# A change to a kernel

A Trainium2 kernel in raw Bass. Each change is traced through the code before it is run; then its result is given, and at the end why.

## The inputs

From the reference program:

~~~python
D_MODEL = 1024
BATCH = 1
SEQ = 512
DEPTH = 1
D_MIX = D_MODEL
HGRN_W = D_MIX // 2
CONV_W = D_MIX - HGRN_W
HGRN_HEADS = 4
HGRN_DV = HGRN_W // HGRN_HEADS
HGRN_DK = 128
HGRN_F = HGRN_HEADS * HGRN_DK
CONV_GROUPS = 8
CONV_K = 3
CHUNK = 64
MEM_LEN = 256
MEM_HEADS = 4
MEM_HD = D_MODEL // MEM_HEADS
D_FF = int(math.ceil(8 * D_MODEL / 3 / 256) * 256)
EPS = 1e-6
IN_COLS = 3 * HGRN_F // HGRN_F * 0 + HGRN_F + HGRN_F + HGRN_W + HGRN_W + 3 * CONV_W
MOBA_HEADS = 8
MOBA_HEAD_DIM = 64
MOBA_BLOCK = 256
MOBA_TOPK = 3
MOBA_Q_CHUNK = 16
MOBA_WIDTH = MOBA_HEADS * MOBA_HEAD_DIM
DIFF_HEADS = 4
DIFF_HEAD_DIM = 64
DIFF_Q_BLOCK = 128
DIFF_WIDTH = DIFF_HEADS * 2 * DIFF_HEAD_DIM
N_BRANCHES = 2
IN_COLS_2 = 3 * MOBA_WIDTH + 3 * DIFF_WIDTH + N_BRANCHES * D_MODEL
D_FF_2 = -(-8 * D_MODEL // (3 * 256)) * 256
NORM_EPS = 1e-6
SUBLN_EPS = 1e-5
ALIBI_MAX_BIAS = 8.0
NEG = -1e30
_drawn_inputs = setup_inputs
def setup_inputs(seed=0):
    out = dict(first_inputs(seed))
    for name, value in second_inputs(seed + 1).items():
        if name != "x":
            out[name + "_2"] = value
    return out
def setup_inputs(seed=0):
    import zlib
    import numpy as np
    out = dict(_drawn_inputs(seed))
    spreads = {}
    factors = {'ffn1_norm': 3.141,
     'lb_param': 8.0,
     'hgrn_out_norm': 5.346,
     'xattn_norm': 8.0,
     'mem_norm': 8.0,
     'ffn2_norm': 5.593,
     'lam_q1_2': 4.186,
     'lam_k1_2': 3.546}
    for name, (base, spread) in spreads.items():
        noise = np.random.default_rng([zlib.crc32(name.encode()), seed]).standard_normal(out[name].shape)
        drawn = base * np.exp(spread * noise) if base else spread * noise
        out[name] = __import__('jax').numpy.asarray(drawn.astype(out[name].dtype))
    for name, factor in factors.items():
        out[name] = (out[name] * factor).astype(out[name].dtype)
    return out
~~~

## The kernel

This version passes the check below. Parts that the changes do not touch are left out, as marked.

~~~python
import math
from contextlib import ExitStack
import concourse.bass as bass
from concourse import mybir
F32 = mybir.dt.float32
F32R = mybir.dt.float32r
I32 = mybir.dt.int32
ACT = mybir.ActivationFunctionType
ALU = mybir.AluOpType
AX_X = mybir.AxisListType.X
P = 128
T = 512
# ... lines 13 to 17 left out
FC = FF // P
# ... lines 19 to 27 left out
W = 2048
# ... lines 29 to 35 left out
GATE_UNITS, DOWN_UNITS = FC, FC // 2
FFN_UNITS = GATE_UNITS + DOWN_UNITS
# ... lines 38 to 51 left out
U_FFN3 = U_OUT2 + SQUARE_UNITS
UNITS = U_FFN3 + FFN_UNITS
# ... lines 54 to 84 left out
def two_blocks(nc, a, out):
    with ExitStack() as ctx:
        def sem(name):
            return ctx.enter_context(nc.semaphore(name))
# ... lines 89 to 97 left out
        whi = [sb(f"w_hi{s}", [P, W], F32R) for s in range(2)]
        wlo = [sb(f"w_lo{s}", [P, W], F32R) for s in range(2)]
# ... lines 100 to 117 left out
        small = sb("small", [P, 80], F32)
# ... lines 119 to 123 left out
        KB = 1024
# ... lines 125 to 153 left out
        vmh = at("mem_v_hi", [P, 2, D], F32R, arena + 8 * KB)
        vml = at("mem_v_lo", [P, 2, D], F32R, arena)
        qx = at("att_q", [P, C, T], F32, arena + 24 * KB)
        px = at("att_p", [P, TT, MEM], F32, arena + 40 * KB)
        qxl = at("att_q_lo", [P, C, T], F32R, arena + 24 * KB)
        qxh = at("att_q_hi", [P, C, T], F32R, arena + 73 * KB)
        pth = at("att_pt_hi", [P, 2, T], F32R, arena + 44 * KB)
        ptl = at("att_pt_lo", [P, 2, T], F32R, arena + 89 * KB)
        ga = at("gate_a", [P, C, T], F32, arena)
        mq = at("moba_q", [P, HEADS, T], F32, arena + 16 * KB)
        dq = at("diff_q", [P, HEADS, T], F32, arena + 24 * KB)
        dk = at("diff_k", [P, HEADS, T], F32, arena + 32 * KB)
        dv = at("diff_v", [P, TT, T], F32, arena + 40 * KB)
        mk = at("moba_k", [P, HEADS, T], F32, arena + 48 * KB)
        kdh = at("map_kk_hi", [P, T], F32R, arena + 92 * KB)
        qst = at("map_q_hi_lo", [P, T], F32R, arena + 94 * KB)
        mv = at("moba_v", [P, TT, T], F32, arena + 56 * KB)
        gb = at("gate_b", [P, C, T], F32, arena + 48 * KB)
        mhi = at("merged_hi", [P, C, T], F32R, arena + 16 * KB)
        mlo = at("merged_lo", [P, C, T], F32R, arena + 32 * KB)
        pm = [at(f"map_p{s}", [P, 1280], F32, arena + (64 + 5 * s) * KB) for s in range(2)]
        ptm = at("map_pt", [P, 1280], F32, arena + 74 * KB)
        dist = at("distance", [P, T], F32, arena + 79 * KB)
        bias = [at(f"alibi{s}", [P, T], F32, arena + (81 + 2 * s) * KB) for s in range(2)]
        ysq = at("diff_y_sq", [P, T], F32, arena + 85 * KB)
        lastsq = at("last_squares", [P, C, T], F32, arena + 64 * KB)
        yrstd = at("diff_y_rstd", [P, T], F32, arena + 87 * KB)
        stat = at("map_stats", [P, 2, 4, 4], F32, arena + 89 * KB)
        lamv = at("lam_vectors", [P, 4, 64], F32, arena + 90 * KB)
        lams = at("lam_tmp", [P, 64], F32, arena + 91 * KB)
        assert arena_size >= 96 * KB
        def gain(name, c):
            return gains[:, GAIN_AT[name] + c:GAIN_AT[name] + c + 1]
        LB, LBE, OMLB, SUBG = 0, 24, 8, 12
        NLAM, LSUM, LEXP = 13, 16, 18
        SS, RT3 = 32, 44
        GG, RTOK, PG, XSQ = 48, 56, 64, 72
# ... lines 191 to 196 stand in the diff
        first_hi, first_lo = sem("first_hi"), sem("first_lo")
        first_sq, first_diag = sem("first_sq"), sem("first_diag")
        gain1_loaded, gains_loaded, taps_loaded = sem("gain1_loaded"), sem("gains_loaded"), sem("taps_loaded")
        gain1_t, gain1_ready = sem("gain1_t"), sem("gain1_ready")
        mem_loaded, lam_loaded, stored = sem("mem_loaded"), sem("lam_loaded"), sem("stored")
        ident_steps, dist_steps = sem("ident_steps"), sem("dist_steps")
        gains_t, gains_ready, small_steps, lb_exp = sem("gains_t"), sem("gains_ready"), sem("small_steps"), sem("lb_exp")
        mask_iota, mask_steps = sem("mask_iota"), sem("mask_steps")
        x_turned, x_ready = sem("x_turned"), sem("x_ready")
        sq_ready, sq_added, sq_summed = sem("sq_ready"), sem("sq_added"), sem("sq_summed")
        ln_done, rstd_ready, final_steps = sem("ln_done"), sem("rstd_ready"), sem("final_steps")
        rstd_turned, rtok_ready = sem("rstd_turned"), sem("rtok_ready")
        n_hi_ready, n_ready, n_used = sem("n_hi_ready"), sem("n_ready"), sem("n_used")
        scaled, half_done = sem("scaled"), sem("half_done")
        gu_scaled, silu_ready, h_product = sem("gu_scaled"), sem("silu_ready"), sem("h_product")
        h_hi_ready, h_ready, down_done = sem("h_hi_ready"), sem("h_ready"), sem("down_done")
        m1_act, m1_dve, m1_fn = sem("m1_act"), sem("m1_dve"), sem("m1_fn")
        q_scaled, f_steps, logf_ready = sem("q_scaled"), sem("f_steps"), sem("logf_ready")
        conv_pad, conv_steps = sem("conv_pad"), sem("conv_steps")
        mem_turned, memt_ready, memsq_ready, mem_summed = sem("mem_turned"), sem("memt_ready"), sem("memsq_ready"), sem("mem_summed")
        mem_rstd, mem_scaled, mem_hi_ready, mem_ready = sem("mem_rstd"), sem("mem_scaled"), sem("mem_hi_ready"), sem("mem_ready")
        sums_ready, decay_ready, qk_ready, qk_used = sem("sums_ready"), sem("decay_ready"), sem("qk_ready"), sem("qk_used")
        diag_done = sem("diag_done")
        s32_steps, scores_dve, scores_act = sem("s32_steps"), sem("scores_dve"), sem("scores_act")
        o_done, o_copied, o_summed, o_rstd, y_steps = sem("o_done"), sem("o_copied"), sem("o_summed"), sem("o_rstd"), sem("y_steps")
        y1_hi, y1_ready, pt_zero = sem("y1_hi"), sem("y1_ready"), sem("pt_zero")
        qx_ready, sx_done, mx_ready, px_ready, px_norm = sem("qx_ready"), sem("sx_done"), sem("mx_ready"), sem("px_ready"), sem("px_norm")
        px_inv = sem("px_inv")
        tx_done, ptx_ready, ax_done, ax_read, ax_hi, ax_ready = sem("tx_done"), sem("ptx_ready"), sem("ax_done"), sem("ax_read"), sem("ax_hi"), sem("ax_ready")
        qx_scaled, qx_hi, km_hi, km_ready = sem("qx_scaled"), sem("qx_hi"), sem("km_hi"), sem("km_ready")
        vm_hi, vm_ready, ptx_hi = sem("vm_hi"), sem("vm_ready"), sem("ptx_hi")
        pair_loaded = [sem("pair_loaded0"), sem("pair_loaded1")]
        pair_hi, pair_ready = sem("pair_hi"), sem("pair_ready")
        v_done = sem("v_done")
        m2_act, m2_dve, m2_tanh = sem("m2_act"), sem("m2_dve"), sem("m2_tanh")
        lam_steps, lam_exp, bias_ready = sem("lam_steps"), sem("lam_exp"), sem("bias_ready")
        map_scores, map_max, map_neg, map_exp = sem("map_scores"), sem("map_max"), sem("map_neg"), sem("map_exp")
# ... lines 234 to 263 left out
        def _(sp):
            def slot_free(par, half):
                sp.wait_ge(w_lo_ready, 2 * half + par - 1)
# ... lines 267 to 287 left out
            def load_ffn(base, gate, up, down):
# ... lines 289 to 300 left out
                with sp.Fori(1, GATE_UNITS // 2) as i:
                    for j in range(2):
                        gate_up((base + j) % 2, i + (base + j) // 2, 2 * i + j, True)
                b = base + GATE_UNITS
                with sp.Fori(0, DOWN_UNITS // 2) as i:
                    for j in range(2):
                        down_pair((b + j) % 2, i + (b + j) // 2, 2 * i + j)
                u = b + DOWN_UNITS - 1
                down_pair(u % 2, u // 2, DOWN_UNITS - 1)
# ... lines 310 to 367 left out
            load_ffn(U_FFN3, a["w_gate_2"][0], a["w_up_2"][0], a["w_down_2"][0])
            ov = out.rearrange("b (i p) d -> p (b i) d", p=P)
            sp.wait_ge(unit_done, U_FFN3 + GATE_UNITS)
# ... lines 371 to 377 left out
        def _(pool):
# ... lines 379 to 384 left out
            def add_squares(g, chunks=range(1, C)):
                for c in chunks:
# ... lines 387 to 390 left out
                    pool.tensor_tensor(sumsq[:, :], sumsq[:, :], sq[n % 2][:, :], ALU.add).then_inc(sq_added, 1)
            def hgrn_sums(h):
# ... lines 393 to 395 left out
                pool.memset(suf, 0.0).then_inc(sums_ready, 1)
                pool.wait_ge(logf_ready, h + 1)
                for l in range(LEVELS - 1):
                    L = 1 << l
                    n = T // (2 * L)
                    whole_odd = pairs(pre, L, 1)[:, :, L - 1:L].to_broadcast([P, n, L])
                    whole_even = pairs(pre, L, 0)[:, :, L - 1:L].to_broadcast([P, n, L])
                    pool.wait_ge(decay_ready, 2 * (LEVELS * h + l) + 2)
                    pool.wait_ge(sums_ready, 17 * h + 1 + 2 * l)
                    pool.tensor_tensor(pairs(suf, L, 0), pairs(suf, L, 0), whole_odd, ALU.add).then_inc(sums_ready, 1)
                    pool.wait_ge(sums_ready, 17 * h + 2 + 2 * l)
                    pool.tensor_tensor(pairs(pre, L, 1), pairs(pre, L, 1), whole_even, ALU.add).then_inc(sums_ready, 1)
            for i in range(TT):
                pool.wait_ge(first_sq, i + 1)
                pool.tensor_scalar(sumsq[:, i * P:(i + 1) * P], ident[:, :], small[:, XSQ + i:XSQ + i + 1], None,
                                   ALU.mult).then_inc(first_diag, 1)
            add_squares(S_MIX1)
            for n in range(3):
                pool.wait_ge(memsq_ready, n + 1)
                half = 4 >> n
                pool.tensor_tensor(memsq[:, 0:half, :], memsq[:, 0:half, :], memsq[:, half:2 * half, :],
                                   ALU.add).then_inc(memsq_ready, 1)
            pool.wait_ge(mem_turned, 4)
            pool.memset(pt[:, :], 0.0).then_inc(pt_zero, 1)
            for h in range(HEADS):
                hgrn_sums(h)
            for g in (S_ATT, S_FFN2, S_FINAL):
                add_squares(g)
            pool.wait_ge(unit_done, U_MIX2)
            pool.iota(dist[:, :], [[-1, T]], base=T - P, channel_multiplier=1,
                      allow_small_or_imprecise_dtypes=True).then_inc(dist_steps, 1)
            pool.wait_ge(dist_steps, 1)
            pool.affine_select(dist[:, :], dist[:, :], [[-1, T]], ALU.is_ge, MASKED, base=T - P,
                               channel_multiplier=1).then_inc(dist_steps, 1)
            pool.wait_ge(dist_steps, 2)
            for m in range(MAPS):
                if m >= 2:
# ... lines 433 to 438 stand in the diff
                pe.matmul(acc, w_hi, x_hi, start=start, stop=False)
                pe.matmul(acc, w_hi, x_lo, start=False, stop=False)
                return pe.matmul(acc, w_lo, x_hi, start=False, stop=stop)
            def unit_split(u):
                pe.wait_ge(w_lo_ready, u + 1)
            def dense_released(u, pair, xh, xl):
                unit_split(u)
                s = u % 2
                for m in range(2):
                    for k in range(C):
                        w0 = k * 256 + m * P
                        mm = products(bank[pair + m][:, :], whi[s][:, w0:w0 + P], wlo[s][:, w0:w0 + P],
                                      xh[:, k, :], xl[:, k, :], k == 0, k == C - 1)
                        if k == C - 1 or m:
                            mm.then_inc(unit_done if m and k == C - 1 else n_used, 1)
            def dense(u, pair, xh, xl, wait_x=None, width=T, hooks=None, order=range(C), released=0):
                unit_split(u)
                s = u % 2
                for n, k in enumerate(order):
                    if wait_x is not None:
                        wait_x(k)
                    for m in range(2):
                        w0 = k * 256 + m * P
                        mm = products(bank[pair + m][:, 0:width], whi[s][:, w0:w0 + P], wlo[s][:, w0:w0 + P],
                                      xh[:, k, :], xl[:, k, :], n == 0, n == C - 1)
                    if n == C - 1:
                        mm.then_inc(unit_done, 1)
                    elif n < released:
                        mm.then_inc(n_used, 1)
                    if hooks and n in hooks:
                        hooks[n]()
            def dense_half(u, first_bank, half, xh, xl, hooks=None):
                unit_split(u)
                s = u % 2
                for m in range(2):
                    for k in range(C):
                        w0 = k * 256 + m * P
                        mm = products(bank[first_bank + m][:, HALF[0]], whi[s][:, w0:w0 + P], wlo[s][:, w0:w0 + P],
# ... lines 477 to 481 left out
            def dense_values(u, part, first_bank, xh, xl, tiles, hooks=None, free=None):
                unit_split(u)
                s = u % 2
                for i in range(tiles):
# ... lines 486 to 488 left out
                    for kk in range(4):
                        k, w0 = 4 * part + kk, slice(kk * 512, kk * 512 + 512)
                        begin, end = part == 0 and kk == 0, part == 1 and kk == 3
                        pe.matmul(acc, xh[:, k, t0], whi[s][:, w0], start=begin, stop=False)
                        pe.matmul(acc, xl[:, k, t0], whi[s][:, w0], start=False, stop=False)
                        mm = pe.matmul(acc, xh[:, k, t0], wlo[s][:, w0], start=False, stop=end)
# ... lines 495 to 518 left out
            def ffn_products(f, base, index, sums, tokens=False):
                h0 = FC * f
                def gate_up(u, j, par, jj, first, hooks=None):
                    pe.wait_ge(w_lo_ready, u + 1)
                    if not first:
                        pe.wait_ge(gu_scaled, 2 * (j + (h0 - 1)))
                    for k in range(C):
                        if first and jj == 0:
                            pe.wait_ge(n_ready, C * index + k + 1)
                        for g in range(2):
                            w0 = (g * C + k) * P
                            mm = products(bank[2 * jj + g][:, :], whi[par][:, w0:w0 + P], wlo[par][:, w0:w0 + P],
# ... lines 531 to 547 left out
                def half_units():
                    hooks = {(0, 0, 1): lambda: sum_post(1), (0, 1, 4): turn_first, (1, 1, 2): sum_last, (1, 1, 6): turn_rest}
                    for half in range(2):
                        for jj in range(2):
# ... lines 552 to 554 left out
                            for k in range(C):
                                if jj == 0:
                                    pe.wait_ge(n_ready, C * index + half_count(half, k))
                                for g in range(2):
                                    w0 = (g * C + k) * P
                                    mm = products(bank[2 * jj + g][:, HALF[half]], whi[par][:, w0:w0 + P],
                                                  wlo[par][:, w0:w0 + P], nhi[:, k, HALF[half]], nlo[:, k, HALF[half]],
# ... lines 562 to 566 left out
                if f == 0:
                    for k in range(C):
                        pe.wait_ge(n_ready, k + 1)
                        for g in range(2):
                            if k in (0, 4):
                                pe.wait_ge(*((w_lo_ready, 1) if k and g else (first_lo, k // 2 + g + 1)))
                            w0 = (g * C + k) * P
                            mm = products(bank[g][:, :], whi[0][:, w0:w0 + P], wlo[0][:, w0:w0 + P],
# ... lines 575 to 589 left out
                with pe.Fori(1, GATE_UNITS // 2) as i:
# ... lines 591 to 597 left out
                def down(u, n, par, first=False, last=False):
                    pe.wait_ge(w_lo_ready, u + 1)
                    pe.wait_ge(h_ready, 2 * n + (h0 + 2))
                    for d in ([4, 5, 6, 7, 0, 1, 2, 3] if first else range(C)):
                        if first and d == 0:
                            pe.wait_ge(gu_scaled, 2 * (h0 + FC))
                        for kk in range(2):
                            w0 = kk * D + d * P
                            xh, xl = chunk(2 * n + kk)
                            mm = products(bank[d][:, :], whi[par][:, w0:w0 + P], wlo[par][:, w0:w0 + P],
# ... lines 608 to 611 left out
                def down_tokens(u, n, par, first=False, last=False):
                    pe.wait_ge(w_lo_ready, u + 1)
# ... lines 614 to 616 left out
                    for i in ((2, 3, 0, 1) if first else range(TT)):
                        if first and i == 0:
                            pe.wait_ge(gu_scaled, 2 * (h0 + FC))
                        for halves in (((0,), (1,)) if last and i == TT - 1 else ((0, 1),)):
                            for kk in range(2):
                                xh, xl = [v[:, i * P:(i + 1) * P] for v in chunk(2 * n + kk)]
                                for x_part, w_part, begin, end in ((xh, whi, True, False), (xh, wlo, False, False),
                                                                   (xl, whi, False, True)):
# ... lines 625 to 632 left out
                b = base + GATE_UNITS
                down(b, 0, b % 2, first=True)
                if tokens:
                    for n in range(1, DOWN_UNITS - 2):
                        down(b + n, n, (b + n) % 2)
                else:
                    with pe.Fori(0, (DOWN_UNITS - 3) // 2) as i:
                        for j in range(2):
                            down(2 * i + (b + 1 + j), 2 * i + (1 + j), (b + 1 + j) % 2)
                for n in (DOWN_UNITS - 2, DOWN_UNITS - 1):
                    down(b + n, n, (b + n) % 2, last=(n == DOWN_UNITS - 1))
# ... lines 644 to 926 left out
            for j in range(BRANCH_UNITS):
# ... lines 928 to 932 left out
                for m in range(4):
# ... lines 934 to 937 left out
                    for k in range(4):
# ... lines 939 to 941 left out
                        mm = products(bank[(4 if j == 2 else 0) + m][:, :], whi[u % 2][:, w0:w0 + P], wlo[u % 2][:, w0:w0 + P],
# ... lines 943 to 964 left out
            ffn_products(2, U_FFN3, N_FFN3, S_FFN3, tokens=True)
        @block.scalar
        def _(act):
            def split(par, half, first=False):
                act.wait_ge(w_loaded[par], 32 * half + (32 if par else 0))
                if not first:
                    act.wait_ge(unit_done, 2 * half + (par - 1))
                act.copy(whi[par][:, :], raw[par][:, :]).then_inc(w_hi_ready, 1)
            def split_unit(u):
                if u < UNITS:
                    split(u % 2, u // 2, first=(u < 2))
            def square(g, c, source, w=0, scale=1.0):
# ... lines 977 to 983 left out
                act.activation(dst[:, :], source, ACT.Square, scale=scale).then_inc(sq_ready, 1)
            def feed(use, version, name, g, next_unit, released=None, last_unit=None, lag=0):
                for c in range(C + lag):
# ... lines 987 to 997 left out
                    act.activation(nhi[:, c, :], x[:, c, :], ACT.Copy, scale=gain(name, c)).then_inc(n_hi_ready, 1)
                    if c == C - 1 and not lag:
                        split_unit(next_unit)
                    if c >= lag:
                        square(g, c - lag, x[:, c - lag, :])
            def inverse_root(g, r, b=7, load=True):
                if load:
                    act.preload_act_table_set("natural_log_exp_and_others")
                act.wait_ge(sq_summed, summed_count(g))
                act.activation(sumsq[:, :], bank[b][:, :], ACT.Ln, scale=1.0 / D, bias=EPS).then_inc(ln_done, 1)
                act.wait_ge(ln_done, r + 1)
                act.activation(rstd[:, :], sumsq[:, :], ACT.Exp, scale=-0.5).then_inc(rstd_ready, 1)
            def copy_turned(i, dst):
                for half in range(2):
                    act.copy(dst[:, i % 2, T * half:T * half + T],
                             bank[4 + 2 * (i % 2) + half][:, :]).then_inc(xt_ready, 1)
            def ffn_steps(f, base):
                h0 = FC * f
                def gate_up(par, half, j, jj):
                    if not isinstance(j, int) or j:
                        split(par, half)
                    act.wait_ge(gu_scaled, 2 * j + (2 * h0 + 1))
                    act.activation(sq[jj][:, :], sq[jj][:, :], ACT.Silu).then_inc(silu_ready, 1)
                    act.wait_ge(h_product, j + (h0 + 1))
                    if isinstance(j, int):
                        dst = hhi[:, j, :]
                    else:
                        dst = hhi[:, bass.ds(j, 1), :].rearrange("p o t -> p (o t)")
                    act.copy(dst, tmp[jj][:, :]).then_inc(h_hi_ready, 1)
                b = base + 2
                if f == 2:
                    inverse_root(S_FFN3, R_FFN3, load=False)
                for j in range(2):
                    gate_up((b + j) % 2, (b + j) // 2, j, j)
                    if f == 2 and j == 1:
                        act.wait_ge(xt_turned, TT)
                        for i in (2, 3):
                            copy_turned(i, x_tok_b)
                with act.Fori(1, GATE_UNITS // 2) as i:
# ... lines 1037 to 1045 stand in the diff
            for name, rows in GAIN_ROWS:
                src = a[name]
                if len(src.shape) == 2:
                    src = src.rearrange("a d -> (a d)")
                act.dma_start(gain_rows[GAIN_AT[name]:GAIN_AT[name] + rows, :],
                              src.rearrange("(c p) -> c p", p=P)).then_inc(gain1_loaded if name == "ffn1_norm" else gains_loaded, 16)
            act.dma_start(convw[:, :, :], a["conv_w"][0].rearrange("(c p) j -> p c j", p=P)).then_inc(taps_loaded, 16)
            def first_split(half, g):
                cols = slice((C * g + 4 * half) * P, (C * g + 4 * half + 4) * P)
                act.wait_ge(first_loaded[half][g], 16)
                act.copy(whi[0][:, cols], raw[0][:, cols]).then_inc(w_hi_ready if half and g else first_hi, 1)
            def keep_x(c):
                act.wait_ge(n_ready, c + 1)
                act.copy(x[:, c, :], bank[X_BANK[c]][:, :]).then_inc(x_ready, 1)
            act.wait_ge(gain1_ready, 1)
            for half in range(2):
                if half == 0:
                    first_split(0, 0)
                for c in range(4 * half, 4 * half + 4):
                    if c in (1, 5):
                        first_split(half, 1)
                    act.wait_ge(x_turned, c + 1)
                    act.activation(nhi[:, c, :], bank[X_BANK[c]][:, :], ACT.Copy, scale=gain("ffn1_norm", c)).then_inc(n_hi_ready, 1)
                if half == 0:
                    for c in range(4):
                        keep_x(c)
                    first_split(1, 0)
            split_unit(1)
            for c in range(4, C):
                keep_x(c)
            for i in range(TT):
                for half in range(2):
                    act.wait_ge(x_loaded[half][i], 16)
                if i:
                    act.wait_ge(first_sq, i)
                act.activation(xsq[:, :], x_tok[:, i, :], ACT.Square, accum_out=small[:, XSQ + i:XSQ + i + 1]).then_inc(first_sq, 1)
            split_unit(2)
            inverse_root(S_FFN1, R_FFN1)
            act.wait_ge(small_steps, 4)
            act.activation(small[:, LBE:LBE + 8], small[:, LBE:LBE + 8], ACT.Exp).then_inc(lb_exp, 1)
# ... lines 1086 to 1109 left out
            def hgrn_values(i):
                if i < TT - 1:
                    act.wait_ge(v_done, VALUES_BEFORE["mix1"] + i + 1)
                act.activation(hv[:, i, :], bank[i][:, :], ACT.Copy, scale=small[:, RTOK + i:RTOK + i + 1]).then_inc(m1_act, 1)
            for v in range(MIX1_UNITS + SQUARE_UNITS):
# ... lines 1115 to 1119 left out
                if v == 2:
                    act.preload_act_table_set("natural_log_exp_and_others")
                    act.wait_ge(mem_summed, 1)
                    act.activation(orstd[:, 0:MEM], bank[4][:, 0:MEM], ACT.Ln, scale=1.0 / D, bias=EPS).then_inc(mem_rstd, 1)
                    act.wait_ge(mem_rstd, 1)
                    act.activation(orstd[:, 0:MEM], orstd[:, 0:MEM], ACT.Exp, scale=-0.5).then_inc(mem_rstd, 1)
# ... lines 1126 to 1144 left out
                if v == 2:
                    act.wait_ge(rstd_turned, 1)
                    act.copy(small[:, RTOK:RTOK + TT], bank[7][:, 0:TT]).then_inc(rtok_ready, 1)
# ... lines 1148 to 1175 left out
                for h in range(HEADS):
                    if v == 7 + 2 * h:
                        act.wait_ge(o_summed, h + 1)
                        act.activation(orstd[:, :], bank[6][:, :], ACT.Ln, scale=1.0 / P, bias=EPS).then_inc(o_rstd, 1)
                        act.wait_ge(o_rstd, 2 * h + 1)
                        act.activation(orstd[:, :], orstd[:, :], ACT.Exp, scale=-0.5).then_inc(o_rstd, 1)
# ... lines 1182 to 1202 left out
            def att_exp(h):
                for i in range(TT):
# ... lines 1205 to 1208 left out
                    act.activation(px[:, i, :], bank[4 + i // 2][:, (i % 2) * MEM:(i % 2) * MEM + MEM], ACT.Exp,
                                   bias=small[:, 32 + i:33 + i], accum_out=small[:, 36 + i:37 + i]).then_inc(px_ready, 1)
# ... lines 1211 to 1275 left out
            for c in range(C):
                act.wait_ge(x_ready, C * X_FFN2 + c + 1)
                act.activation(nhi[:, c, :], x[:, c, :], ACT.Copy, scale=small[:, GG + c:GG + c + 1]).then_inc(n_hi_ready, 1)
# ... lines 1279 to 1284 left out
            act.activation(sumsq[:, :], bank[6][:, :], ACT.Ln, scale=1.0 / D, bias=EPS).then_inc(ln_done, 1)
            act.wait_ge(ln_done, R_FINAL + 1)
            act.activation(sumsq[:, :], sumsq[:, :], ACT.Exp, scale=-0.5).then_inc(rstd_ready, 1)
            split_unit(U_MIX2 + 2)
            act.wait_ge(final_steps, 2)
            act.activation(rstd[:, :], rstd[:, :], ACT.Ln, scale=1.0 / D, bias=EPS).then_inc(ln_done, 1)
            act.wait_ge(ln_done, R_MIX2 + 1)
            act.activation(rstd[:, :], rstd[:, :], ACT.Exp, scale=-0.5).then_inc(rstd_ready, 1)
            def map_values(v, i):
                if i < TT - 1:
                    act.wait_ge(v_done, VALUES_BEFORE["moba" if v < 4 else "diff"] + i + 1)
                act.activation((mv if v < 4 else dv)[:, i, :], bank[i][:, :], ACT.Copy,
                               scale=small[:, RTOK + i:RTOK + i + 1]).then_inc(m2_act, 1)
# ... lines 1298 to 1329 left out
            def map_root(h):
# ... lines 1331 to 1333 left out
                act.activation(yrstd[:, :], bank[7][:, :], ACT.Ln, scale=1.0 / P, bias=EPS_SUBLN).then_inc(yb_rstd, 1)
                act.wait_ge(yb_rstd, 2 * h + 1)
                act.activation(yrstd[:, :], yrstd[:, :], ACT.Exp, scale=-0.5).then_inc(yb_rstd, 1)
# ... lines 1337 to 1340 left out
            for v in range(MIX2_UNITS + 2):
# ... lines 1342 to 1345 left out
                if v < MIX2_UNITS:
# ... lines 1347 to 1351 left out
                    if v == 3:
                        act.wait_ge(lam_steps, 2)
                        act.activation(small[:, LEXP:LEXP + 2], small[:, LSUM:LSUM + 2], ACT.Exp).then_inc(lam_exp, 1)
                    if v == 2:
                        act.wait_ge(rstd_turned, 2)
                        act.copy(small[:, RTOK:RTOK + TT], bank[5][:, 0:TT]).then_inc(rtok_ready, 1)
# ... lines 1358 to 1377 left out
                if 12 <= v < MIX2_UNITS:
                    for b in range(2):
                        g_ = (ga if v < 16 else gb)[:, 2 * (v % 4) + b, :]
                        act.wait_ge(m2_dve, 16 + 2 * (v - 12) + b + 1)
                        act.activation(g_, g_, ACT.Tanh, scale=0.5).then_inc(m2_tanh, 1)
# ... lines 1383 to 1399 left out
            def post_chunk(c, half=None):
# ... lines 1401 to 1412 left out
                act.activation(dst, bank[b][:, src], ACT.Square, scale=0.5).then_inc(sq_ready, 1)
                act.activation(ypost[:, c, cols], bank[b][:, src], ACT.Copy, scale=small[:, PG + c:PG + c + 1]).then_inc(ypost_ready, 1)
            def post_root(half):
                cols = HALF[half]
                act.wait_ge(sq_summed, summed_count(S_POST2) + half)
                act.activation(sumsq[:, cols], bank[4 * half][:, HALF[0]], ACT.Ln, scale=1.0 / D, bias=EPS).then_inc(ln_done, 1)
                act.wait_ge(ln_done, R_POST2 + half + 1)
                act.activation(rstd[:, cols], sumsq[:, cols], ACT.Exp, scale=-0.5).then_inc(rstd_ready, 1)
            def last_hi(c, half):
                act.wait_ge(x_ready, C * X_MIX2 + half_count(half, c))
                act.activation(nhi[:, c, HALF[half]], x[:, c, HALF[half]], ACT.Copy,
                               scale=gain("norm_ffn_pre_g_2", c)).then_inc(n_hi_ready, 1)
# ... lines 1425 to 1434 left out
            split_unit(U_FFN3)
# ... lines 1436 to 1441 left out
            split_unit(U_FFN3 + 1)
# ... lines 1443 to 1451 left out
            split_unit(U_FFN3 + 2)
            ffn_steps(2, U_FFN3)
            act.preload_act_table_set("natural_log_exp_and_others")
            for i in range(TT):
                for half in range(2):
# ... lines 1457 to 1462 left out
                    act.activation(sq[half][:, :], bank[2 * i + half][:, :], ACT.Square,
                                   accum_out=small[:, SS + 2 * i + half:SS + 2 * i + half + 1]).then_inc(y3_sq, 1)
                act.wait_ge(y3_sum, i + 1)
                root = small[:, RT3 + i:RT3 + i + 1]
                act.activation(root, root, ACT.Ln, scale=1.0 / D, bias=EPS).then_inc(y3_root, 1)
                act.wait_ge(y3_root, 2 * i + 1)
                act.activation(root, root, ACT.Exp, scale=-0.5).then_inc(y3_root, 1)
        @block.vector
        def _(dve):
            def split(par, half):
                dve.wait_ge(w_hi_ready, 2 * half + (par + 1))
                dve.tensor_tensor(wlo[par][:, :], raw[par][:, :], whi[par][:, :].bitcast(F32), ALU.subtract).then_inc(w_lo_ready, 1)
            def split_unit(u):
                if u < UNITS:
                    split(u % 2, u // 2)
# ... lines 1478 to 1483 left out
            def add_down(f, base, use, gain_at):
                for c in range(C):
# ... lines 1486 to 1489 left out
                    dve.scalar_tensor_tensor(x[:, c, :], bank[c][:, :], 0.5, x[:, c, :], ALU.mult, ALU.add).then_inc(x_ready, 1)
# ... lines 1491 to 1493 left out
            def add_square(base, stage, use, name):
                for j in range(SQUARE_UNITS):
                    if j < 3:
                        split_unit(base + j + 2)
                    for c in (2 * j, 2 * j + 1):
                        if c == C - 2:
                            dve.wait_ge(n_used, C * stage + 1)
                        else:
                            dve.wait_ge(unit_done, base + j + 1)
                        dve.tensor_tensor(x[:, c, :], bank[c % 4][:, :], x[:, c, :], ALU.add).then_inc(x_ready, 1)
                        if c == C - 2:
                            for done in range(C - 2):
                                lo(use, named(name), done)
                for c in (C - 2, C - 1):
                    lo(use, named(name), c)
            def ffn_steps(f, base, root):
                h0 = FC * f
                def gate_up(par, half, j, jj, first):
                    if not isinstance(j, int) or j:
                        split(par, half)
                    dve.wait_ge(unit_done, 2 * half + (par - 1))
                    if not first:
                        dve.wait_ge(h_ready, j + (h0 - 1))
                    dve.tensor_tensor(sq[jj][:, :], bank[2 * jj][:, :], rstd[:, :], ALU.mult).then_inc(gu_scaled, 1)
                    dve.tensor_tensor(tmp[jj][:, :], bank[2 * jj + 1][:, :], rstd[:, :], ALU.mult).then_inc(gu_scaled, 1)
                    dve.wait_ge(silu_ready, j + (h0 + 1))
                    dve.wait_ge(gu_scaled, 2 * j + (2 * h0 + 2))
                    dve.tensor_tensor(tmp[jj][:, :], sq[jj][:, :], tmp[jj][:, :], ALU.mult).then_inc(h_product, 1)
                    dve.wait_ge(h_hi_ready, j + (h0 + 1))
                    if isinstance(j, int):
                        dst, hi = hlo[:, j, :], hhi[:, j, :].bitcast(F32)
                    else:
                        dst = hlo[:, bass.ds(j, 1), :].rearrange("p o t -> p (o t)")
                        hi = hhi[:, :, :].bitcast(F32)[:, bass.ds(j, 1), :].rearrange("p o t -> p (o t)")
                    dve.tensor_tensor(dst, tmp[jj][:, :], hi, ALU.subtract).then_inc(h_ready, 1)
                b = base + 2
                split_unit(b)
                dve.wait_ge(rstd_ready, root + 1)
                for j in range(2):
                    gate_up((b + j) % 2, (b + j) // 2, j, j, True)
                with dve.Fori(1, GATE_UNITS // 2) as i:
# ... lines 1535 to 1543 stand in the diff
            dve.tensor_scalar(maskt[:, 0, :], maskt[:, 0, :], 31, None, ALU.bitwise_and).then_inc(mask_steps, 1)
            dve.wait_ge(mask_steps, 1)
            dve.tensor_tensor(maskt[:, 2, :], maskt[:, 1, :], maskt[:, 0, :], ALU.is_gt).then_inc(mask_steps, 1)
            dve.tensor_tensor(masks[:, 0, :], maskt[:, 1, :], maskt[:, 0, :], ALU.bitwise_xor).then_inc(mask_steps, 1)
            dve.wait_ge(mask_steps, 3)
            for l in range(5):
                dve.scalar_tensor_tensor(masks[:, 1 + l, :], masks[:, 0, :], float(1 << l), maskt[:, 2, :],
                                         ALU.is_ge, ALU.mult).then_inc(mask_steps, 1)
            dve.wait_ge(mask_steps, 8)
            dve.tensor_scalar(masks[:, 0, :], masks[:, 0, :], 0.0, None, ALU.is_equal).then_inc(mask_steps, 1)
            dve.wait_ge(gain1_t, 1)
            dve.tensor_copy(gains[:, 0:C], bank[2][:, 0:C]).then_inc(gain1_ready, 1)
            dve.wait_ge(gain1_ready, 1)
            def first_split(half, g):
                cols = slice((C * g + 4 * half) * P, (C * g + 4 * half + 4) * P)
                dve.wait_ge(*((w_hi_ready, 1) if half and g else (first_hi, 2 * half + g + 1)))
                dve.tensor_tensor(wlo[0][:, cols], raw[0][:, cols], whi[0][:, cols].bitcast(F32),
                                  ALU.subtract).then_inc(w_lo_ready if half and g else first_lo, 1)
            for half in range(2):
                if half == 0:
                    first_split(0, 0)
                for c in range(4 * half, 4 * half + 4):
                    dve.wait_ge(n_hi_ready, c + 1)
                    dve.scalar_tensor_tensor(nlo[:, c, :], bank[X_BANK[c]][:, :], gain("ffn1_norm", c), nhi[:, c, :].bitcast(F32),
                                             ALU.mult, ALU.subtract).then_inc(n_ready, 1)
                    if c in (0, 4):
                        first_split(half, 1)
                if half == 0:
                    first_split(1, 0)
            split_unit(1)
            dve.wait_ge(gains_t, 1)
            dve.tensor_copy(gains[:, C:GAINS], bank[6][:, C:GAINS]).then_inc(gains_ready, 1)
            dve.wait_ge(gains_ready, 1)
            g0 = GAIN_AT["lb_param"]
            r0, r1 = gains[:, g0:g0 + 4], gains[:, g0 + 4:g0 + 8]
            dve.tensor_tensor(small[:, LB:LB + 4], r0, r1, ALU.max).then_inc(small_steps, 1)
            dve.wait_ge(small_steps, 1)
            dve.tensor_tensor(small[:, LBE:LBE + 4], r0, small[:, LB:LB + 4], ALU.subtract).then_inc(small_steps, 1)
            dve.tensor_tensor(small[:, LBE + 4:LBE + 8], r1, small[:, LB:LB + 4], ALU.subtract).then_inc(small_steps, 1)
            dve.tensor_scalar(small[:, SUBG:SUBG + 1], gain("diff_subln_g_2", 0), 1.0 - LAM_INIT, None, ALU.mult).then_inc(small_steps, 1)
            dve.tensor_tensor(small[:, GG:GG + C], gains[:, GAIN_AT["final_norm"]:GAIN_AT["final_norm"] + C],
                              gains[:, GAIN_AT["norm_mix_pre_g_2"]:GAIN_AT["norm_mix_pre_g_2"] + C], ALU.mult).then_inc(small_steps, 1)
            dve.tensor_scalar(small[:, PG:PG + C], gains[:, GAIN_AT["norm_mix_post_g_2"]:GAIN_AT["norm_mix_post_g_2"] + C],
# ... lines 1587 to 1589 left out
            dve.tensor_tensor(small[:, LB:LB + 4], small[:, LBE:LBE + 4], small[:, LBE + 4:LBE + 8], ALU.add).then_inc(small_steps, 1)
            dve.wait_ge(small_steps, 7)
            dve.reciprocal(small[:, LB + 4:LB + 8], small[:, LB:LB + 4]).then_inc(small_steps, 1)
            dve.wait_ge(small_steps, 8)
            dve.tensor_tensor(small[:, LB:LB + 4], small[:, LBE:LBE + 4], small[:, LB + 4:LB + 8], ALU.mult).then_inc(small_steps, 1)
            dve.wait_ge(small_steps, 9)
            dve.tensor_scalar(small[:, OMLB:OMLB + 4], small[:, LB:LB + 4], -1.0, 1.0, ALU.mult, ALU.add).then_inc(small_steps, 1)
# ... lines 1597 to 1637 left out
            def convolve(c):
                dve.wait_ge(m1_dve, 16 + c + 1)
                dve.tensor_scalar(cv[:, c, :], cu[:, c, 0:T], convw[:, c, 0:1], None, ALU.mult).then_inc(conv_steps, 1)
                for j in (1, 2):
                    dve.wait_ge(conv_steps, 4 * c + j)
                    dve.scalar_tensor_tensor(cv[:, c, :], cu[:, c, j:T + j], convw[:, c, j:j + 1], cv[:, c, :],
                                             ALU.mult, ALU.add).then_inc(conv_steps, 1)
                dve.wait_ge(conv_steps, 4 * c + 3)
                dve.tensor_tensor(cv[:, c, :], cv[:, c, :], rstd[:, :], ALU.mult).then_inc(conv_steps, 1)
            for v in range(MIX1_UNITS + SQUARE_UNITS):
# ... lines 1648 to 1670 left out
                if v in (2, 3):
                    for h in (2 * (v - 2), 2 * (v - 2) + 1):
                        dve.wait_ge(m1_fn, 4 + h + 1)
                        dve.tensor_scalar(hf[:, h, :], hf[:, h, :], small[:, OMLB + h:OMLB + h + 1],
                                          small[:, LB + h:LB + h + 1], ALU.mult, ALU.add).then_inc(f_steps, 1)
                        dve.wait_ge(f_steps, 2 * h + 1)
                        dve.tensor_scalar(hk[:, h, :], hf[:, h, :], -1.0, 1.0, ALU.mult, ALU.add).then_inc(f_steps, 1)
# ... lines 1678 to 1733 left out
            def att_max(h):
                for b in range(2):
# ... lines 1736 to 1738 left out
                    dve.tensor_reduce(small[:, 32 + 2 * b:34 + 2 * b], bank[4 + b][:, :].rearrange("p (i m) -> p i m", i=2),
                                      AX_X, ALU.max, negate=True).then_inc(mx_ready, 1)
            def att_norm(h):
                dve.wait_ge(px_ready, TT * h + TT)
                dve.reciprocal(small[:, 40:44], small[:, 36:40]).then_inc(px_inv, 1)
                dve.wait_ge(px_inv, h + 1)
                for i in range(TT):
                    dve.tensor_scalar(px[:, i, :], px[:, i, :], small[:, 40 + i:41 + i], None, ALU.mult).then_inc(px_norm, 1)
# ... lines 1747 to 1802 left out
            add_down(1, U_FFN2, N_MIX2, lambda c: small[:, GG + c:GG + c + 1])
            split_unit(U_MIX2 + 1)
            for c in range(1, C):
# ... lines 1806 to 1808 left out
                dve.tensor_tensor(rstd[:, :], rstd[:, :], sq[n % 2][:, :], ALU.add).then_inc(sq_added, 1)
# ... lines 1810 to 1818 left out
            def difference_factor():
                dve.wait_ge(lam_loaded, 64)
                for n in range(2):
                    dve.tensor_tensor_reduce(lams[:, :], lamv[:, 2 * n, :], lamv[:, 2 * n + 1, :], 1.0, 0.0, ALU.mult, ALU.add,
                                             small[:, LSUM + n:LSUM + n + 1]).then_inc(lam_steps, 1)
                    dve.wait_ge(lam_steps, n + 1)
                dve.wait_ge(lam_exp, 1)
                dve.tensor_tensor(small[:, NLAM:NLAM + 1], small[:, LEXP + 1:LEXP + 2], small[:, LEXP:LEXP + 1], ALU.subtract).then_inc(lam_steps, 1)
                dve.wait_ge(lam_steps, 3)
                dve.tensor_scalar(small[:, NLAM:NLAM + 1], small[:, NLAM:NLAM + 1], -LAM_INIT, None, ALU.add).then_inc(lam_steps, 1)
                dve.wait_ge(lam_steps, 4)
            def map_maxima(m):
# ... lines 1831 to 1837 left out
                for n, i in enumerate((3, 2, 0, 1)):
# ... lines 1839 to 1842 left out
                    dve.tensor_tensor_reduce(pm[m % 2][:, TILE_AT[i]:TILE_AT[i] + w], b[:, col:col + w],
                                             bias[m % 2][:, (3 - i) * P:T], 1.0, -3.0e38, ALU.add, ALU.max,
# ... lines 1845 to 1852 left out
            def map_softmax(m):
# ... lines 1854 to 1858 left out
                if m >= 8 and m % 2:
                    dve.tensor_scalar(st[:, 3, :], st[:, 3, :], small[:, NLAM:NLAM + 1], None, ALU.mult).then_inc(map_inv, 1)
                    dve.wait_ge(map_inv, inv + 1)
                for n, i in enumerate((3, 2, 0, 1)):
                    w = P * (i + 1)
                    p_ = pm[m % 2][:, TILE_AT[i]:TILE_AT[i] + w]
                    if m >= 8 and m % 2:
                        dve.scalar_tensor_tensor(p_, p_, st[:, 3, i:i + 1], pm[0][:, TILE_AT[i]:TILE_AT[i] + w],
                                                 ALU.mult, ALU.add).then_inc(map_norm, 1)
# ... lines 1868 to 1870 left out
            def branch(j):
                for m in range(4):
# ... lines 1873 to 1878 left out
                    if j < 2:
                        dve.scalar_tensor_tensor(ga[:, c, :], ga[:, c, :], 1.0, bank[m][:, :], ALU.add, ALU.mult).then_inc(br_a, 1)
                    else:
                        dve.scalar_tensor_tensor(gb[:, c, :], gb[:, c, :], 1.0, bank[(4 if j == 2 else 0) + m][:, :],
                                                 ALU.add, ALU.mult).then_inc(br_b, 1)
# ... lines 1884 to 1887 left out
                        dve.tensor_tensor(tmp[c % 2][:, :], ga[:, c, :], gb[:, c, :], ALU.add).then_inc(br_sum, 1)
# ... lines 1889 to 1899 left out
            for v in range(MIX2_UNITS + 2):
# ... lines 1901 to 1936 left out
                if v - 5 >= 9 and (v - 5) % 2:
# ... lines 1938 to 1940 left out
                    dve.scalar_tensor_tensor(dq[:, h, :], dq[:, h, :], small[:, SUBG:SUBG + 1], yrstd[:, :],
# ... lines 1942 to 1953 left out
            def post_sum(c, half=None):
# ... lines 1955 to 1957 left out
                dve.tensor_tensor(sumsq[:, cols], sumsq[:, cols], sq[c % 2][:, cols], ALU.add).then_inc(sq_added, 1)
# ... lines 1959 to 1963 left out
            def post_half(half, between):
# ... lines 1965 to 1967 left out
                for c in range(C):
# ... lines 1969 to 1971 left out
                    dve.tensor_tensor(x[:, c, cols], tmp[c % 2][:, cols], x[:, c, cols], ALU.add).then_inc(x_ready, 1)
# ... lines 1973 to 1981 left out
            def between_first(c):
                if c == 1:
                    post_sum(4, 1)
                if c == 3:
                    split_unit(U_FFN3)
# ... lines 1987 to 1997 left out
            split_unit(U_FFN3 + 1)
            post_half(1, lambda c: None)
            for c in range(1, C):
                dve.wait_ge(sq_ready, last_square(c))
                dve.wait_ge(sq_added, last_add(c) - 1)
                dve.tensor_tensor(sumsq[:, :], lastsq[:, 0, :] if c == 1 else sumsq[:, :], lastsq[:, c, :], ALU.add).then_inc(sq_added, 1)
            ffn_steps(2, U_FFN3, R_FFN3)
            dve.wait_ge(post_loaded, 16)
            for i in range(TT):
                root = small[:, RT3 + i:RT3 + i + 1]
                dve.wait_ge(y3_sq, 2 * i + 2)
                dve.tensor_tensor(root, small[:, SS + 2 * i:SS + 2 * i + 1], small[:, SS + 2 * i + 1:SS + 2 * i + 2],
                                  ALU.add).then_inc(y3_sum, 1)
# ... lines 2011 to 2015 left out
                for half in range(2):
# ... lines 2017 to 2019 left out
                    dve.scalar_tensor_tensor(out_tok[:, i, cols], out_tok[:, i, cols], root, xt,
                                             ALU.mult, ALU.add).then_inc(out_ready, 1)
INPUTS = ["x", "mem", "ffn1_norm", "ffn1_gate", "ffn1_up", "ffn1_down", "mix_norm", "w_in", "lb_param",
# ... lines 2023 to 2025 left out
          "w_out_2", "norm_mix_post_g_2", "norm_ffn_pre_g_2", "w_gate_2", "w_up_2", "w_down_2",
# ... lines 2027 to 2041 left out
~~~

## The check

Each version is built for the chip and then run in the instruction-level simulator with its race detector on. The run must end, and the outputs must be finite and agree with the reference within bounds. A version can fail by a data race, a semaphore race, a deadlock, NaN or inf, wrong values, a read of memory that it has not written, or a refusal by the build. The simulator fills memory that was never written with NaN and refuses most reads of bytes that still belong to an earlier tile.

## Change 1, to the kernel above

~~~diff
--- before.py
+++ after.py
@@ -191,6 +191,7 @@
         bank = [ctx.enter_context(nc.psum_tensor(f"bank{b}", [P, 512], F32)) for b in range(8)]
         w_loaded = [sem("w_loaded0"), sem("w_loaded1")]
         w_hi_ready, w_lo_ready = sem("w_hi_ready"), sem("w_lo_ready")
+        w_neg, w_added = sem("w_neg"), [sem("w_added0"), sem("w_added1")]
         unit_done = sem("unit_done")
         x_loaded = [[sem(f"x_loaded{half}_{i}") for i in range(TT)] for half in range(2)]
         first_loaded = [[sem(f"first_loaded{half}_{g}") for g in range(2)] for half in range(2)]
@@ -433,6 +434,11 @@
                     pool.wait_ge(map_max, 4 * (m - 1))
                 slope = MOBA_SLOPES[m] if m < 8 else DIFF_SLOPES[(m - 8) // 2]
                 pool.tensor_scalar(bias[m % 2][:, :], dist[:, :], -slope, None, ALU.mult).then_inc(bias_ready, 1)
+            down3 = a["w_down_2"][0].rearrange("(k p) n -> p k n", p=P)
+            for n in range(2, DOWN_UNITS - 1):
+                pool.wait_ge(w_neg, n - 1)
+                pool.dma_start(wlo[(U_FFN3 + GATE_UNITS + n) % 2][:, :].rearrange("p (k n) -> p k n", k=2),
+                               down3[:, 2 * n:2 * n + 2, :], accum_op=ALU.add).then_inc(w_added[n % 2], 16)
         @block.tensor
         def _(pe):
             def products(acc, w_hi, w_lo, x_hi, x_lo, start, stop):
@@ -1037,9 +1043,15 @@
                     for j in range(2):
                         gate_up((b + j) % 2, i + (b + j) // 2, 2 * i + j, j)
                 b = base + GATE_UNITS + 2
-                with act.Fori(0, (DOWN_UNITS - 3) // 2) as i:
-                    for j in range(2):
-                        split((b + j) % 2, i + (b + j) // 2)
+                if f == 2:
+                    for n in range(DOWN_UNITS - 3):
+                        split_unit(b + n)
+                        act.wait_ge(w_hi_ready, b + n + 1)
+                        act.activation(wlo[(b + n) % 2][:, :], whi[(b + n) % 2][:, :].bitcast(F32), ACT.Copy, scale=-1.0).then_inc(w_neg, 1)
+                else:
+                    with act.Fori(0, (DOWN_UNITS - 3) // 2) as i:
+                        for j in range(2):
+                            split((b + j) % 2, i + (b + j) // 2)
                 for n in (DOWN_UNITS - 3, DOWN_UNITS - 2):
                     split_unit(b + n)
             act.preload_act_table_set("natural_log_exp_and_others")
@@ -1535,9 +1547,14 @@
                     for j in range(2):
                         gate_up((b + j) % 2, i + (b + j) // 2, 2 * i + j, j, False)
                 b = base + GATE_UNITS + 2
-                with dve.Fori(0, (DOWN_UNITS - 3) // 2) as i:
-                    for j in range(2):
-                        split((b + j) % 2, i + (b + j) // 2)
+                if f == 2:
+                    for n in range(DOWN_UNITS - 3):
+                        dve.wait_ge(w_added[n % 2], 16 * (n // 2 + 1))
+                        dve.memset(small[:, (20 if n < 4 else 72) + n:(21 if n < 4 else 73) + n], 0.0).then_inc(w_lo_ready, 1)
+                else:
+                    with dve.Fori(0, (DOWN_UNITS - 3) // 2) as i:
+                        for j in range(2):
+                            split((b + j) % 2, i + (b + j) // 2)
                 for n in (DOWN_UNITS - 3, DOWN_UNITS - 2):
                     split_unit(b + n)
             dve.wait_ge(mask_iota, 2)
~~~

### Trace

**Step 1. The hunks.**
- Semaphores: `w_neg` and `w_added[0..1]` are added, three in all.
- Pool, at the end of its stream: for n = 2..DOWN_UNITS-2, wait `w_neg`, then an accumulating DMA from `w_down_2` into `wlo[...]`, incrementing `w_added[n % 2]` by 16.
- Scalar, f == 2: the split loop over the down units is unrolled. Each trip gains a wait on `w_hi_ready` and a negated copy `whi` → `wlo`, which increments `w_neg`.
- Vector, f == 2: the subtraction becomes a wait on `w_added` plus a one-column memset of `small`, which increments `w_lo_ready`.

**Step 2. Constants.**
D_FF is 11 * 256 = 2816, so FC = 22, GATE_UNITS = 22, DOWN_UNITS = 11 and FFN_UNITS = 33. Let B = U_FFN3. In scalar and vector, `b = B + 24`, so trip n serves unit B+24+n, which is down unit n+2. Trips 0..7 serve down units 2..9. Pool's `range(2, DOWN_UNITS - 1)` is also 2..9, eight DMAs. The tail `(8, 9)` gives B+32 (down unit 10, old path) and B+33 = UNITS, which `if u < UNITS` drops. Down units 0 and 1 are split by the gate steps j = 20 and 21. No unit is missed or served twice.

**Step 3. Slots.**
Pool picks `wlo[(U_FFN3 + GATE_UNITS + n) % 2]`. Scalar picks `wlo[(b + n') % 2]` with n' = n-2, so b+n' = B+22+n. The slots are identical for every n and either parity of B.

**Step 4. The counts of `w_neg`.**
Pool n=2 waits 1, met by scalar trip 0. Pool n=5 waits 4, met by trip 3. Pool n=9 waits 8, met by trip 7. One engine increments in order, and each increment rides on the activation that writes the negation.

**Step 5. The counts of `w_added`.**
Vector trip 0 waits `w_added[0]` ≥ 16, from pool n=2. Trip 1 waits `w_added[1]` ≥ 16, from n=3. Trip 4 waits `w_added[0]` ≥ 48, from n=2,4,6. Trip 7 waits `w_added[1]` ≥ 64, from n=3,5,7,9. Could two DMAs in flight share one semaphore, so partial increments fill a count? The Trainium skill's DMA page warns that engine completions of a later DMA can satisfy an earlier wait. Pool n=4 needs `w_neg` ≥ 3, so scalar trip 2. That split waits `unit_done` ≥ u-1, which means down unit 2 has been multiplied. PE ran it only after `pe.wait_ge(w_lo_ready, u + 1)`, which vector gave after the full 16. At most one DMA per parity is therefore in flight.

**Step 6. Is `wlo[s]` free when scalar negates into it?**
`split` waits `act.wait_ge(unit_done, 2 * half + (par - 1))`, that is u-1, so unit u-2, the slot's previous reader, is complete. The previous writer of the slot is ordered through PE. For trip 0, u = B+24 and the previous unit is B+22, down unit 0, split by vector and waited for by PE. The negation comes behind that wait on scalar.

**Step 7. Is `whi[s]` complete when the negation reads it?**
Scalar now waits `act.wait_ge(w_hi_ready, b + n + 1)`. Unit 0 adds exactly one to `w_hi_ready` (other quarters use `first_hi`), so the count equals the unit number plus one. This wait closes the same-engine read after write.

**Step 8. The removed vector wait on `w_hi_ready`.**
PE relied on vector to order `whi`. The chain is now scalar copy, `w_hi_ready`, negation, `w_neg`, Pool DMA, full `w_added`, memset, `w_lo_ready`, PE. It covers both `whi` and `wlo`. The DMA's read-modify-write has no concurrent accessor: scalar is done by `w_neg`, and PE has not started. Each destination element is named once.

**Step 9. `raw` and the loader.**
SP reuses `raw` after `w_lo_ready`. Its only reader for these units is the scalar copy, which precedes that increment. Down unit 10's subtraction waits `w_hi_ready` ≥ B+33, whose copy waited for down unit 8 to finish, so it cannot meet the DMA for unit 8.

**Step 10. Cycle search.**
Scalar trip 0 needs down unit 0 done, which needs gate products and units already split. Scalar trip 1 needs down unit 1, already split too. Trip 2 needs down unit 2, hence scalar trip 0, Pool n=2 and vector trip 0, all earlier. Pool enters after the `bias` loop, whose waits concern the earlier maps. No edge points back.

**Step 11. The memset columns.**
n=0..3 gives columns 20..23; n=4..7 gives 76..79, the last being `small[:, 79:80]` of 80. Printed neighbours: LSUM 16..17, LEXP 18..19, LBE 24..31, PG 64..71, XSQ 72..75. SS 32..39 and RT3 44..47 are elsewhere. Left-out lines could use these columns, but nothing printed does.

**Step 12. Layout of the added operand.**
`(k p) n -> p k n` with `2 * n:2 * n + 2` gives [128, 2, 1024], which equals the viewed `wlo` of 2048 columns. PE's `w0 = kk * D + d * P` in `down` is the same layout against chunks 2n+kk. `down_tokens`' weight slice and the SP load lines are left out. The value is -hi + w, the same residual as `raw - whi`; negating an already rounded `whi` is exact.

**Step 13. Legality of the DMA.**
The destination is F32R and the source is the input tensor. The Trainium skill's DMA page says a float32r destination always casts and that casts and accumulation both belong to GpSimd's software path; this DMA is issued there. It does not say whether the two combine in one transfer, nor whether rounding comes before the addition. If the source were rounded first, the residual would vanish for eight of eleven down units, a small loss of precision. That remains open. No PSUM operand is involved. Partitions come from dim 0 and runs are contiguous 4 KiB rows, so descriptor counts are modest.

**Step 14. Weighing.**
Counts, slots, ordering and columns all agree. The riskiest new access is the accumulating write to `wlo`, ordered before by `pool.wait_ge(w_neg, n - 1)` and after by `dve.wait_ge(w_added[n % 2], 16 * (n // 2 + 1))`. The residual risk is a refusal of, or early rounding in, the accumulating cast. The forecast is a pass.

Verdict before the run: it passes the check (chance of passing: 70 in 100).

### Result

The version passed the check. It also gave the right result on a Trainium2 chip.

## Why change 1 passed

A near version failed with a semaphore race:

~~~text
SemaphoreRace: Pool (I-1041) increments semaphore 105:w_added from 16 to 32 and is not ordered after DVE (I-11183)'s wait for it >= 16, which can be met by Pool (I-1039) (incremented it to 16) and also by this update: on hardware the wait may pass after either.
~~~

From that version to this one:

~~~diff
--- before.py
+++ after.py
@@ -192,5 +192,5 @@
         w_loaded = [sem("w_loaded0"), sem("w_loaded1")]
         w_hi_ready, w_lo_ready = sem("w_hi_ready"), sem("w_lo_ready")
-        w_neg, w_added = sem("w_neg"), sem("w_added")
+        w_neg, w_added = sem("w_neg"), [sem("w_added0"), sem("w_added1")]
         unit_done = sem("unit_done")
         x_loaded = [[sem(f"x_loaded{half}_{i}") for i in range(TT)] for half in range(2)]
@@ -439,5 +439,5 @@
                 pool.wait_ge(w_neg, n - 1)
                 pool.dma_start(wlo[(U_FFN3 + GATE_UNITS + n) % 2][:, :].rearrange("p (k n) -> p k n", k=2),
-                               down3[:, 2 * n:2 * n + 2, :], accum_op=ALU.add).then_inc(w_added, 16)
+                               down3[:, 2 * n:2 * n + 2, :], accum_op=ALU.add).then_inc(w_added[n % 2], 16)
         @block.tensor
         def _(pe):
@@ -1550,6 +1550,6 @@
                 if f == 2:
                     for n in range(DOWN_UNITS - 3):
-                        dve.wait_ge(w_added, 16 * (n + 1))
-                        dve.memset(lams[:, 0:1], 0.0).then_inc(w_lo_ready, 1)
+                        dve.wait_ge(w_added[n % 2], 16 * (n // 2 + 1))
+                        dve.memset(small[:, (20 if n < 4 else 72) + n:(21 if n < 4 else 73) + n], 0.0).then_inc(w_lo_ready, 1)
                 else:
                     with dve.Fori(0, (DOWN_UNITS - 3) // 2) as i:
~~~

The easiest place to break is the count on the accumulating DMAs. Pool's n=3 waits only `w_neg` ≥ 2. Scalar trip 1 supplies that once down unit 1 is multiplied, with no need for down unit 2. So the DMAs for n=2 and n=3 can be in flight together.

In the near version both raised one `w_added`. The message shows the increment from 16 to 32 unordered after Vector's wait for 16; the pair is likely n=3 against trip 0's wait. The DMA page of the Trainium skill says why it matters: 16 engines each add one, so a later DMA's early completions can fill an earlier count.

`.then_inc(w_added[n % 2], 16)` with `dve.wait_ge(w_added[n % 2], 16 * (n // 2 + 1))` separates the neighbours. The next DMA on `w_added[0]`, n=4, needs `w_neg` ≥ 3. Scalar trip 2 first waits `unit_done` ≥ U_FFN3 + 25, which includes down unit 2. PE multiplies that only after Vector passed its wait for 16 and raised `w_lo_ready`. The same chain closes each later pair.

The memset target also changed, from `lams[:, 0:1]` each trip to a separate `small` column; the message does not mention it.

The trace in hindsight. The forecast was right. Step 5 decided it: it raised the shared-semaphore hazard and closed it per parity through `unit_done` and PE. The recount gives trips 0 to 7 serving down units 2 to 9, waits of 16, 16, 32, 32, 48, 48, 64, 64, and columns 20 to 23 and 76 to 79.

Steps 11 and 12 leaned on left-out lines for other users of those columns, the SP loads and the weight slice in `down_tokens`. Step 13's doubt is partly settled: the build accepts an accumulating DMA into a float32r tile, and the result is right in the simulator and on the chip. Whether the source is rounded before the addition is not shown by a result within bounds.

To carry over. When split work moves to DMAs counted on a semaphore, check for each wait whether the next DMA on that semaphore is ordered after the wait or after the increments that the wait counts; if it is ordered after neither, use a semaphore per slot and trace the chain that orders its reuse.
